# ScalarE-queue DMA transpose within the scratch buffer, added around the x1 row-squares step

A Trainium2 kernel in raw Bass, reviewed for correctness before it was run.

## The reference

~~~python
import math
import jax, jax.numpy as jnp
from jax import lax
import numpy as np
D_MODEL = 2048
BATCH = 1
SEQ = 256
DEPTH = 2
CHUNK = 64
Q_BLOCK = 128
N_A = DEPTH // 2
N_B = DEPTH - N_A
CONV_E = D_MODEL
CONV_WIDTH = 31
DIFF_HEADS = 8
DIFF_HEAD_DIM = 128
DIFF_QK = DIFF_HEADS * 2 * DIFF_HEAD_DIM
DIFF_V = DIFF_HEADS * 2 * DIFF_HEAD_DIM
EPS = 1e-6
def _rms_norm(x, g):
    xf = x.astype(jnp.float32)
    y = xf * lax.rsqrt(jnp.mean(xf * xf, axis=-1, keepdims=True) + EPS)
    return (y * g.astype(jnp.float32)).astype(x.dtype)
def _layer_norm(x, g, b):
    xf = x.astype(jnp.float32)
    mu = jnp.mean(xf, axis=-1, keepdims=True)
    xc = xf - mu
    y = xc * lax.rsqrt(jnp.mean(xc * xc, axis=-1, keepdims=True) + EPS)
    return (y * g.astype(jnp.float32) + b.astype(jnp.float32)).astype(x.dtype)
def _depthwise_causal_conv(y, w, b):
    e = y.shape[-1]
    out = lax.conv_general_dilated(
        y, w.reshape(CONV_WIDTH, 1, e).astype(y.dtype),
        window_strides=(1,), padding=[(CONV_WIDTH - 1, 0)],
        dimension_numbers=("NWC", "WIO", "NWC"), feature_group_count=e)
    return out + b.astype(y.dtype)
def _conformer_layer(x, norm_g, w_in, dw_w, dw_b, ln_g, ln_b, w_out):
    h = _rms_norm(x, norm_g)
    u = h @ w_in
    a, b, z = jnp.split(u, 3, axis=-1)
    y = a * jax.nn.sigmoid(b)
    y = _depthwise_causal_conv(y, dw_w, dw_b)
    y = jax.nn.silu(_layer_norm(y, ln_g, ln_b))
    y = y * jax.nn.silu(z)
    return x + y @ w_out
def _diff_attention(q, k, v, lam):
    bsz, s, h, _, dh = q.shape
    nb = s // Q_BLOCK
    qb = q.reshape(bsz, nb, Q_BLOCK, h, 2, dh).transpose(1, 0, 2, 3, 4, 5)
    key_chunk = jnp.arange(s) // CHUNK
    def block(args):
        q_blk, start = args
        q_chunk = (start + jnp.arange(Q_BLOCK)) // CHUNK
        mask = key_chunk[None, :] <= q_chunk[:, None]
        sc = jnp.einsum("bqhmd,bkhmd->bhmqk", q_blk, k,
                        preferred_element_type=jnp.float32)
        sc = jnp.where(mask, sc, -jnp.inf)
        p = jax.nn.softmax(sc, axis=-1).astype(v.dtype)
        o = jnp.einsum("bhmqk,bkhe->bqhme", p, v)
        return o[:, :, :, 0] - lam * o[:, :, :, 1]
    starts = jnp.arange(nb) * Q_BLOCK
    out = lax.map(block, (qb, starts))
    return out.transpose(1, 0, 2, 3, 4).reshape(bsz, s, h, 2 * dh)
def _diff_layer(x, k, v, norm_g, w_in, q_norm_g, lam_p, subln_g, w_out, layer_idx):
    bsz, s, _ = x.shape
    lam_init = 0.8 - 0.6 * math.exp(-0.3 * (layer_idx - 1))
    h = _rms_norm(x, norm_g)
    u = h @ w_in
    q = u[..., :DIFF_QK].reshape(bsz, s, DIFF_HEADS, 2, DIFF_HEAD_DIM)
    z = u[..., DIFF_QK:]
    q = _rms_norm(q, q_norm_g) * (DIFF_HEAD_DIM ** -0.5)
    lp = lam_p.astype(jnp.float32)
    lam = (jnp.exp(jnp.sum(lp[0] * lp[1])) - jnp.exp(jnp.sum(lp[2] * lp[3]))
           + lam_init).astype(x.dtype)
    o = _diff_attention(q, k, v, lam)
    o = _rms_norm(o, subln_g) * (1.0 - lam_init)
    o = o.reshape(bsz, s, DIFF_V) * jax.nn.silu(z)
    return x + o @ w_out
def first_inputs(seed: int = 0) -> dict:
    key = jax.random.key(seed)
    ks = jax.random.split(key, 20)
    def w(k, shape, fan_in):
        return jax.random.normal(k, shape, jnp.float32) * (fan_in ** -0.5)
    def gain(k, shape):
        return 1.0 + 0.02 * jax.random.normal(k, shape, jnp.float32)
    def bias(k, shape):
        return 0.02 * jax.random.normal(k, shape, jnp.float32)
    return {
        "x": jax.random.normal(ks[0], (BATCH, SEQ, D_MODEL), jnp.float32),
        "a_norm_g": gain(ks[1], (N_A, D_MODEL)),
        "a_w_in": w(ks[2], (N_A, D_MODEL, 3 * CONV_E), D_MODEL),
        "a_dw_w": w(ks[3], (N_A, CONV_WIDTH, CONV_E), CONV_WIDTH),
        "a_dw_b": bias(ks[4], (N_A, CONV_E)),
        "a_ln_g": gain(ks[5], (N_A, CONV_E)),
        "a_ln_b": bias(ks[6], (N_A, CONV_E)),
        "a_w_out": w(ks[7], (N_A, CONV_E, D_MODEL), CONV_E),
        "kv_norm_g": gain(ks[8], (D_MODEL,)),
        "w_kv": w(ks[9], (D_MODEL, DIFF_QK + DIFF_V), D_MODEL),
        "k_norm_g": gain(ks[10], (DIFF_HEAD_DIM,)),
        "b_norm_g": gain(ks[11], (N_B, D_MODEL)),
        "b_w_in": w(ks[12], (N_B, D_MODEL, DIFF_QK + DIFF_V), D_MODEL),
        "b_q_norm_g": gain(ks[13], (N_B, DIFF_HEAD_DIM)),
        "b_lambda": 0.1 * jax.random.normal(ks[14], (N_B, 4, DIFF_HEAD_DIM), jnp.float32),
        "b_subln_g": gain(ks[15], (N_B, 2 * DIFF_HEAD_DIM)),
        "b_w_out": w(ks[16], (N_B, DIFF_V, D_MODEL), DIFF_V),
    }
def first_block(x, a_norm_g, a_w_in, a_dw_w, a_dw_b, a_ln_g, a_ln_b, a_w_out,
              kv_norm_g, w_kv, k_norm_g, b_norm_g, b_w_in, b_q_norm_g,
              b_lambda, b_subln_g, b_w_out):
    bsz, s, _ = x.shape
    k = None
    v = None
    for layer in range(DEPTH):
        if layer < N_A:
            x = _conformer_layer(x, a_norm_g[layer], a_w_in[layer], a_dw_w[layer],
                                 a_dw_b[layer], a_ln_g[layer], a_ln_b[layer],
                                 a_w_out[layer])
        else:
            if layer == N_A:
                kv = _rms_norm(x, kv_norm_g) @ w_kv
                k = _rms_norm(kv[..., :DIFF_QK].reshape(
                    bsz, s, DIFF_HEADS, 2, DIFF_HEAD_DIM), k_norm_g)
                v = kv[..., DIFF_QK:].reshape(bsz, s, DIFF_HEADS, 2 * DIFF_HEAD_DIM)
            j = layer - N_A
            x = _diff_layer(x, k, v, b_norm_g[j], b_w_in[j], b_q_norm_g[j],
                            b_lambda[j], b_subln_g[j], b_w_out[j], layer + 1)
    return x
DEPTH_2 = 1
SB_HEADS = 8
SB_HEAD_DIM = 128
SB_WIDTH = SB_HEADS * SB_HEAD_DIM
MLA_HEADS = 8
MLA_NOPE_DIM = 128
MLA_ROPE_DIM = 64
MLA_QK_DIM = MLA_NOPE_DIM + MLA_ROPE_DIM
MLA_V_DIM = 128
MLA_WIDTH = MLA_HEADS * MLA_V_DIM
Q_LORA_RANK = 512
KV_LORA_RANK = 256
ROPE_THETA = 10000.0
D_MIX = SB_WIDTH + MLA_WIDTH
IN_SPLITS = (SB_WIDTH, SB_WIDTH, SB_WIDTH, SB_WIDTH,
             Q_LORA_RANK, KV_LORA_RANK, MLA_ROPE_DIM, MLA_WIDTH)
D_IN = sum(IN_SPLITS)
def rms_norm(x, w):
    xf = x.astype(jnp.float32)
    y = xf * lax.rsqrt(jnp.mean(xf * xf, axis=-1, keepdims=True) + EPS)
    return (y * w.astype(jnp.float32)).astype(x.dtype)
def rope_tables(positions):
    inv_freq = ROPE_THETA ** (-jnp.arange(0, MLA_ROPE_DIM, 2, dtype=jnp.float32) / MLA_ROPE_DIM)
    ang = positions.astype(jnp.float32)[..., None] * inv_freq
    return jnp.cos(ang), jnp.sin(ang)
def apply_rope(x, cos, sin):
    x1, x2 = jnp.split(x.astype(jnp.float32), 2, axis=-1)
    out = jnp.concatenate([x1 * cos - x2 * sin, x2 * cos + x1 * sin], axis=-1)
    return out.astype(x.dtype)
def to_heads(t, n_heads):
    b, s, _ = t.shape
    return t.reshape(b, s, n_heads, -1).transpose(0, 2, 1, 3)
def from_heads(t):
    b, h, s, d = t.shape
    return t.transpose(0, 2, 1, 3).reshape(b, s, h * d)
def stick_breaking_attention(q, k, v):
    seq, d = q.shape[2], q.shape[3]
    scale = 1.0 / math.sqrt(d)
    outs = []
    for b0 in range(0, seq, Q_BLOCK):
        kl = b0 + Q_BLOCK
        z = jnp.einsum('bhqd,bhkd->bhqk', q[:, :, b0:kl], k[:, :, :kl]).astype(jnp.float32) * scale
        t_idx = b0 + jnp.arange(Q_BLOCK)[:, None]
        s_idx = jnp.arange(kl)[None, :]
        before = s_idx < t_idx
        log_keep = jnp.where(before, jax.nn.log_sigmoid(-z), 0.0)
        later = lax.cumsum(log_keep, axis=3, reverse=True) - log_keep
        a = jnp.where(before, jnp.exp(jax.nn.log_sigmoid(z) + later), 0.0)
        outs.append(jnp.einsum('bhqk,bhkd->bhqd', a.astype(v.dtype), v[:, :, :kl]))
    return jnp.concatenate(outs, axis=2)
def chunk_causal_softmax_attention(q, k, v):
    seq, d = q.shape[2], q.shape[3]
    scale = 1.0 / math.sqrt(d)
    outs = []
    for b0 in range(0, seq, Q_BLOCK):
        kl = b0 + Q_BLOCK
        s_ = jnp.einsum('bhqd,bhkd->bhqk', q[:, :, b0:kl], k[:, :, :kl]).astype(jnp.float32) * scale
        t_chunk = (b0 + jnp.arange(Q_BLOCK))[:, None] // CHUNK
        s_chunk = jnp.arange(kl)[None, :] // CHUNK
        s_ = jnp.where(s_chunk <= t_chunk, s_, -jnp.inf)
        p = jax.nn.softmax(s_, axis=-1)
        outs.append(jnp.einsum('bhqk,bhkd->bhqd', p.astype(v.dtype), v[:, :, :kl]))
    return jnp.concatenate(outs, axis=2)
def hybrid_layer(x, cos, sin, pre_norm_w, w_in, q_norm_w, w_q_up, kv_norm_w, w_kv_up, w_out, post_norm_w):
    b, s, _ = x.shape
    h = rms_norm(x, pre_norm_w)
    proj = h @ w_in
    split_pts = tuple(int(i) for i in np.cumsum(IN_SPLITS)[:-1])
    sb_q, sb_k, sb_v, sb_gate, c_q, c_kv, k_rope, mla_gate = jnp.split(proj, split_pts, axis=-1)
    o_a = from_heads(stick_breaking_attention(to_heads(sb_q, SB_HEADS),
                                              to_heads(sb_k, SB_HEADS),
                                              to_heads(sb_v, SB_HEADS)))
    q_full = (rms_norm(c_q, q_norm_w) @ w_q_up).reshape(b, s, MLA_HEADS, MLA_QK_DIM)
    q_nope, q_rot = jnp.split(q_full, [MLA_NOPE_DIM], axis=-1)
    q_rot = apply_rope(q_rot, cos[:, :, None, :], sin[:, :, None, :])
    kv = (rms_norm(c_kv, kv_norm_w) @ w_kv_up).reshape(b, s, MLA_HEADS, MLA_NOPE_DIM + MLA_V_DIM)
    k_nope, v_mla = jnp.split(kv, [MLA_NOPE_DIM], axis=-1)
    k_rot = apply_rope(k_rope, cos, sin)
    k_rot = jnp.broadcast_to(k_rot[:, :, None, :], (b, s, MLA_HEADS, MLA_ROPE_DIM))
    q_mla = jnp.concatenate([q_nope, q_rot], axis=-1).transpose(0, 2, 1, 3)
    k_mla = jnp.concatenate([k_nope, k_rot], axis=-1).transpose(0, 2, 1, 3)
    o_b = from_heads(chunk_causal_softmax_attention(q_mla, k_mla, v_mla.transpose(0, 2, 1, 3)))
    mixed = jnp.concatenate([o_a * jax.nn.silu(sb_gate), o_b * jax.nn.silu(mla_gate)], axis=-1)
    y = mixed @ w_out
    return x + rms_norm(y, post_norm_w)
def second_inputs(seed: int = 0) -> dict:
    key = jax.random.key(seed)
    ks = jax.random.split(key, 12)
    f32 = jnp.float32
    x = jax.random.normal(ks[0], (BATCH, SEQ, D_MODEL), f32)
    positions = jnp.broadcast_to(jnp.arange(SEQ, dtype=jnp.int32)[None, :], (BATCH, SEQ))
    pre_norm_w = 1.0 + 0.05 * jax.random.normal(ks[1], (DEPTH_2, D_MODEL), f32)
    w_in = jax.random.normal(ks[2], (DEPTH_2, D_MODEL, D_IN), f32) * D_MODEL ** -0.5
    q_norm_w = 1.0 + 0.05 * jax.random.normal(ks[3], (DEPTH_2, Q_LORA_RANK), f32)
    w_q_up = jax.random.normal(ks[4], (DEPTH_2, Q_LORA_RANK, MLA_HEADS * MLA_QK_DIM), f32) * Q_LORA_RANK ** -0.5
    kv_norm_w = 1.0 + 0.05 * jax.random.normal(ks[5], (DEPTH_2, KV_LORA_RANK), f32)
    w_kv_up = jax.random.normal(ks[6], (DEPTH_2, KV_LORA_RANK, MLA_HEADS * (MLA_NOPE_DIM + MLA_V_DIM)), f32) * KV_LORA_RANK ** -0.5
    w_out = jax.random.normal(ks[7], (DEPTH_2, D_MIX, D_MODEL), f32) * D_MIX ** -0.5
    post_norm_w = 1.0 + 0.05 * jax.random.normal(ks[8], (DEPTH_2, D_MODEL), f32)
    return {'x': x, 'positions': positions, 'pre_norm_w': pre_norm_w, 'w_in': w_in,
            'q_norm_w': q_norm_w, 'w_q_up': w_q_up, 'kv_norm_w': kv_norm_w, 'w_kv_up': w_kv_up,
            'w_out': w_out, 'post_norm_w': post_norm_w}
def second_block(x, positions, pre_norm_w, w_in, q_norm_w, w_q_up, kv_norm_w, w_kv_up, w_out, post_norm_w):
    cos, sin = rope_tables(positions)
    for i in range(DEPTH_2):
        x = hybrid_layer(x, cos, sin, pre_norm_w[i], w_in[i], q_norm_w[i], w_q_up[i],
                         kv_norm_w[i], w_kv_up[i], w_out[i], post_norm_w[i])
    return x
def setup_inputs(seed=0):
    out = dict(first_inputs(seed))
    for name, value in second_inputs(seed + 1).items():
        if name != "x":
            out[name + "_2"] = value
    return out
def reference(
    x, a_norm_g, a_w_in, a_dw_w, a_dw_b, a_ln_g, a_ln_b, a_w_out, kv_norm_g, w_kv, k_norm_g,
    b_norm_g, b_w_in, b_q_norm_g, b_lambda, b_subln_g, b_w_out, positions_2, pre_norm_w_2,
    w_in_2, q_norm_w_2, w_q_up_2, kv_norm_w_2, w_kv_up_2, w_out_2, post_norm_w_2,
):
    x = first_block(
        x, a_norm_g, a_w_in, a_dw_w, a_dw_b, a_ln_g, a_ln_b, a_w_out, kv_norm_g, w_kv, k_norm_g,
        b_norm_g, b_w_in, b_q_norm_g, b_lambda, b_subln_g, b_w_out,
    )
    return second_block(
        x, positions_2, pre_norm_w_2, w_in_2, q_norm_w_2, w_q_up_2, kv_norm_w_2, w_kv_up_2,
        w_out_2, post_norm_w_2,
    )
_drawn_inputs = setup_inputs
def setup_inputs(seed=0):
    import zlib
    import numpy as np
    out = dict(_drawn_inputs(seed))
    spreads = {}
    factors = {'a_norm_g': 3.519,
     'a_ln_g': 4.238,
     'a_ln_b': 4.827,
     'kv_norm_g': 4.303,
     'k_norm_g': 5.376,
     'b_norm_g': 4.44,
     'b_q_norm_g': 5.962,
     'b_lambda': 4.225,
     'b_subln_g': 21.717,
     'q_norm_w_2': 30.462,
     'kv_norm_w_2': 19.667,
     'pre_norm_w_2': 2.962,
     'post_norm_w_2': 49.4}
    for name, (base, spread) in spreads.items():
        noise = np.random.default_rng([zlib.crc32(name.encode()), seed]).standard_normal(out[name].shape)
        drawn = base * np.exp(spread * noise) if base else spread * noise
        out[name] = __import__('jax').numpy.asarray(drawn.astype(out[name].dtype))
    for name, factor in factors.items():
        out[name] = (out[name] * factor).astype(out[name].dtype)
    return out
~~~

## The kernel before

This version passed the check below.

Parts that the change does not touch are left out, as marked.

~~~python
import math
import numpy as np
import concourse.bass as bass
from concourse import mybir
from contextlib import ExitStack
F32 = mybir.dt.float32
F32R = mybir.dt.float32r
ACT = mybir.ActivationFunctionType
ALU = mybir.AluOpType
AX = mybir.AxisListType
P = 128
SEQ = 256
TT = SEQ // P
D = 2048
KT = D // P
NC = 512
TAPS = 31
PAD = TAPS - 1
EPS = 1e-6
DH = 128
ROT = 64
HEADS = 8
LAM_INIT = 0.8 - 0.6 * math.exp(-0.3 * (2 - 1))
MASKED = -2.0 ** 100
ROPE_THETA = 10000.0
UP = list(range(KT))
CHUNKS = []
# ... lines 28 to 43 left out
C_Z, C_OUT, C_K, C_V, C_Q, C_ZB, C_OUTB = 8, 12, 16, 20, 24, 28, 32
C_CQ, C_CKV, C_QR, C_QN, C_KN, C_VN, C_SBQ, C_SBK, C_SBV, C_MG, C_SG, C_OUT2 = 36, 37, 38, 39, 41, 43, 45, 47, 49, 51, 53, 55
TURNED = set(range(C_QN, C_VN))
BY_HEADS = {C_QR: (DH + ROT, ROT)}
BY_HEADS.update({c: (DH + ROT, DH) for c in range(C_QN, C_KN)})
BY_HEADS.update({c: (2 * DH, DH) for c in range(C_KN, C_SBQ)})
NCH = len(CHUNKS)
UNITS = [(c, i) for c in range(NCH) for i in range(len(CHUNKS[c][3]) // 2)]
# ... lines 52 to 56 left out
DONE = [max(u for u, (c, _) in enumerate(UNITS) if c == n) + 1 for n in range(NCH)]
JUST_DONE = {u: c for c, u in enumerate(DONE)}
FIRST = [next(u for u, (c, _) in enumerate(UNITS) if c == n) for n in range(NCH)] + [len(UNITS)]
NU = len(UNITS)
RAW, RAW_WIDE, PARTS = 4, 6, 3
WIDE_FROM, WIDE_TO = 16, 100
RAW_SLOT = [u % (RAW_WIDE if WIDE_FROM <= u < WIDE_TO else RAW) for u in range(NU)]
LOADS = [2 if c in BY_HEADS else 1 for c, _ in UNITS]
RAW_LOADED = [16 * sum(LOADS[v] for v in range(u + 1) if RAW_SLOT[v] == RAW_SLOT[u]) for u in range(NU)]
RAW_PREV = [max([v for v in range(max(0, u - 8), u) if RAW_SLOT[v] == RAW_SLOT[u]], default=None) for u in range(NU)]
AHEAD = PARTS - 1
LAST = FIRST[NCH - 1]
KEPT = [LAST + s for s in range(4, 8)]
PARTS_WIDE, WIDE_SPLIT = 5, range(15, 105)
PART_SLOT = [u % (PARTS_WIDE if u in WIDE_SPLIT else PARTS) for u in range(NU)]
PART_PREV = [max([v for v in range(max(0, u - 10), u) if PART_SLOT[v] == PART_SLOT[u]], default=None) for u in range(NU)]
SPLIT_AT = [v - AHEAD - min((max(v - WIDE_SPLIT[PARTS - 1], 0) + 1) // 2, PARTS_WIDE - PARTS) * (v in WIDE_SPLIT) for v in range(NU + PARTS_WIDE)]
# ... lines 74 to 77 left out
CONV_FROM = [19, 35, 51, 67]
POOL_FROM, POOL_TO = 18, 92
LO_BY_POOL = [POOL_FROM <= u < POOL_TO for u in range(NU)]
LO_READY = [("w_lo_pool" if LO_BY_POOL[u] else "w_lo_ready", LO_BY_POOL[:u + 1].count(LO_BY_POOL[u])) for u in range(NU)]
PAIRS, SUMS, ADDENDS = [6, 6, 6, 7], 5, 3
PAIR_FROM = [sum(PAIRS[:j]) for j in range(5)]
SOLO_TAPS, PAIR_TAPS = [], []
# ... lines 85 to 89 left out
CONV_TO = 92
ACT_LEAD, DVE_LEAD, PAIR_LAG = -15, 30, 5
PE_ROOM = {u: 27 + 9 * (u % 16 == 3) + 9 * (u in (40, 56, 72, 88)) for u in range(16, CONV_TO + 4)}
ACT_ELSE = {u: 10 + {0: 12, 4: 10, 8: 12}.get(u % 16, 0) for u in range(16, CONV_TO)}
DVE_ELSE = {u: (0 if LO_BY_POOL[u + AHEAD] else 12) + {0: 12, 9: 12}.get(u % 16, 0) for u in range(16, CONV_TO)}
CONV_OPS = {u: [] for u in range(CONV_FROM[0], CONV_TO)}
PAIRS_AT = {u: [] for u in range(CONV_FROM[0], CONV_TO)}
STATS_AT = []
# ... lines 98 to 130 left out
MOMENTS_AT = STATS_AT[3]
NORM_AT = [MOMENTS_AT + at for at in (2, 3, 9, 12)]
Z_EVAC_AT = [73, 80, 89, 96]
Z_AT = [93, 96, 101, 103]
ROPE_AT = FIRST[C_V] + 6
DIFF_FROM, DIFF_STEP = FIRST[C_ZB] - 8, 5
MLA_FROM, MLA_STEP = FIRST[C_SBQ] + 3, 5
SB_FROM, SB_STEP = FIRST[C_MG], 4
Z2_AT = [FIRST[C_ZB] + at for at in (10, 20, 25, 32)]
GATE_AT = [FIRST[C_ZB] + at for at in (11, 12, 21, 22, 26, 27, 33, 35)]
OG_AT = [FIRST[C_ZB] + at for at in (14, 24, 29, 37)]
QU_AT = [FIRST[C_QN + 1] + 1, FIRST[C_KN]]
CKV_AT = FIRST[C_QR] + 3
HG_AT = {"mg": [FIRST[C_MG + 1] + 5, FIRST[C_SG] + 5], "sg": [FIRST[C_SG + 1] + 5, FIRST[C_OUT2] + 4]}
EVENTS = [(n, "lo") for n in ("x0", "x0b", "x1", "x2", "x3")] + [(f"y{j}", "copy") for j in range(4)]
# ... lines 146 to 153 left out
X_AT = [None, 3, 5, 7]
X_LOAD_AT = [None, 4, 5, 6]
X0B_LOAD_AT, X0B_AT, HALVED = 2, 1, 3
N_SMALL = 15
SMALL_AT, TABLES_AT = 4, 13
SQUARES_AT = (6, 8)
WARM_FIRST, WARM_NEXT = 6, 4
T_EVENTS = [(n, k) for n, k in EVENTS if k != "kept"]
T_NO = {n: i for i, (n, _) in enumerate(T_EVENTS)}
LO_NO = {n: i for i, n in enumerate([n for n, k in EVENTS if k != "copy"])}
MUL_NO = {n: i for i, n in enumerate([n for n, k in EVENTS if k == "mul"])}
COPY_NO = {n: i for i, n in enumerate([n for n, k in EVENTS if k == "copy"])}
RS = [("x", 2), ("ln", 2), ("x1", 2)] + [(f"k{j}", 8) for j in range(4)] + [(f"q{j}", 8) for j in range(3)]
RS += [("o0", 2), ("q3", 8)] + [(f"o{h}", 2) for h in range(1, HEADS)] + [("x2", 2), ("cq", 2), ("ckv", 2)]
RS_NO = {n: i for i, (n, _) in enumerate(RS)}
SS_NO = {n: i for i, n in enumerate([n for n, _ in RS if n not in ("x", "ln")])}
BY_DVE = set(range(C_OUT, C_V)) | set(range(C_Q, C_ZB)) | set(range(C_OUTB, C_CQ)) | set(range(C_OUT2, NCH))
ROWS = {}
# ... lines 172 to 175 left out
NROWS = sum(k for _, k in ROWS.values())
PI_A = 6.28125
PI_B = float(np.float32(np.round((2 * math.pi - PI_A) * 2 ** 20) / 2 ** 20))
PI_C = 2 * math.pi - PI_A - PI_B
ROUND = 12582912.0
PI_LOW = 3.1415925
SEMS = """x0_loaded x0b_loaded x1_loaded x2_loaded x3_loaded gain_loaded rows_loaded pos_rows_ready post_gain_loaded out_stored
# ... lines 183 to 195 left out
def hybrid_program(nc, t, out):
    with ExitStack() as ctx:
        def sb(name, shape, dt=F32):
            return ctx.enter_context(nc.sbuf_tensor(name, shape, dt))
        S = {n: ctx.enter_context(nc.semaphore(n)) for n in SEMS}
        x_res = sb("x_res", [P, TT, D])
        with nc.sbuf_tensor("tap_products", [P, SUMS + ADDENDS, 4, SEQ], F32) as tap_products:
# ... lines 203 to 207 left out
        with nc.sbuf_tensor("w_raw", [P, RAW_WIDE, 2 * NC], F32) as w_raw:
# ... lines 209 to 221 left out
        with nc.sbuf_tensor("keep", [P, 2, 384], F32R) as keep:
# ... lines 223 to 226 left out
        with nc.sbuf_tensor("conv_room", [P, KT * (PAD + 2 * SEQ + TAPS) + 2 * SEQ + 4 * P], F32):
            with nc.sbuf_tensor("w_more", [P, 4, 2 * NC], F32R) as w_more:
                pass
        aux = sb("aux", [P, 14592])
        PS = ctx.enter_context(nc.psum_tensor("PS", [P, 8, NC], F32))
# ... lines 232 to 255 left out
        qu_tmp = heads_out[:, 2:4, :, :].rearrange("p a b c -> p a (b c)")
        junk = heads_out[:, :, :, :].rearrange("p a b c -> p (a b c)")
        cursor = [0]
        def small(n):
# ... lines 260 to 274 left out
        pos_f = gains[:, NROWS:NROWS + TT]
        pos_rows_i = probs_t[0:TT, 2 * P:3 * P].bitcast(mybir.dt.int32)
        flat_work = work[:, :, :].rearrange("p a b -> p (a b)")
        lam_rows, pos_rows, table_rows = flat_work[:, 0:4 * P], flat_work[0:TT, 4 * P:5 * P], flat_work[:, 5 * P:6 * P]
# ... lines 279 to 299 left out
        def sb_weight(h):
            return junk[:, 384 * (h % 2):384 * (h % 2) + 384]
        def early_tile(i):
            return PS[:, 4 + i % 2, 0:SEQ]
# ... lines 304 to 315 left out
        def _(sp):
# ... lines 317 to 324 left out
            def small_loads():
                for name, (r, n) in ROWS.items():
# ... lines 327 to 330 left out
                    yield table_rows[r:r + n, :], src.rearrange("(r c) -> r c", c=P)
                yield junk[0:KT, 0:D], t["a_dw_w"][0, 0:KT, :]
                yield junk[KT:2 * KT, 0:D], t["a_dw_w"][0, TAPS - KT:TAPS, :]
                yield lam_rows, t["b_lambda"].rearrange("o a d -> o (a d)").to_broadcast([P, 4 * DH])
                yield pos_rows_i, t["positions_2"][0, :].rearrange("(t p) -> t p", p=P)
# ... lines 336 to 417 left out
        def _(act):
# ... lines 419 to 423 left out
            EXP_LN, SILU, SIGMOID = "natural_log_exp_and_others", "silu_and_others", "sigmoid_and_others"
# ... lines 425 to 429 left out
            act.dma_start(table_rows[0:KT, :], t["a_norm_g"][0, :].rearrange("(r c) -> r c", c=P))\
                .then_inc(S["gain_loaded"], 16)
            def split(u):
                if u >= NU:
# ... lines 434 to 461 left out
            def squares_of_rows(name, tok):
                ins = nc.scalar.activation(junk, x_res[:, tok, :], ACT.Square,
                                           accum_out=root[name]["ss"][:, tok:tok + 1])
                if tok == 0:
# ... lines 466 to 477 left out
            def squares_of_output(c, j):
                for tok in range(TT):
                    if c == NCH - 1:
                        act.wait_ge(S["units_done"], NU) if tok else act.wait_ge(S["tok0_done"], 1)
                    nc.scalar.activation(junk[:, tok * NC:(tok + 1) * NC],
                                         chunk_bank(c, tok), ACT.Square,
                                         accum_out=y_sums[:, 4 * tok + j:4 * tok + j + 1])\
                        .then_inc(S["y_squared"], 1)
                    if c == NCH - 1:
# ... lines 487 to 491 left out
                        nc.scalar.activation(r["y"], r["ln"], ACT.Exp, scale=-0.5).then_inc(S["post_guess"], 1)
            def evacuate(c, dst, func, scale, w=None, last=True):
                if func in (ACT.Silu, ACT.Sigmoid):
                    want(SILU if func == ACT.Silu else SIGMOID)
# ... lines 496 to 501 left out
                return ins
            def copy_pairs(name, dst, scale, n=2):
                transposed(act, name)
                for i in range(n):
                    ins = nc.scalar.activation(dst(i), bank_pair(i), ACT.Copy, scale=scale)
                ins.then_inc(S["t_copied"], 1)
            def stage_at(i):
                return lambda tok: stage[:, i, tok, :]
            def z_stage(j):
                return stage_at(j) if j < 2 else lambda tok: z_late[:, 2 * (j - 2) + tok, :]
            r_x, r_x1, r_x2 = root["x"]["r"], root["x1"]["r"], root["x2"]["r"]
            want(EXP_LN)
            act.wait_ge(S["gain_full"], 1)
            nc.scalar.activation(gains[:, 0:KT], PS[:, 6, 0:KT], ACT.Copy).then_inc(S["gain_ready"], 1)
            act.wait_ge(S["gain_ready"], 1)
            act.wait_ge(S["x0_half"], 1)
            nc.scalar.activation(act_hi("A", 0), early_tile(0), ACT.Copy, scale=gain("a_norm_g", 0))
            hi_parts("x0", "A", 0, "a_norm_g", tiles=(1,), src=early_tile)
            split(0)
            split(1)
            hi_parts("x0b", "A", 0, "a_norm_g", tiles=(2, 3), src=early_tile)
            for u, (c, s) in enumerate(UNITS):
                h, b = divmod(u - MLA_FROM, MLA_STEP)
                if 0 <= h < HEADS:
                    if b == 0:
                        act.wait_ge(S["m_negmax"], h + 1)
                        for tok, (f, e) in enumerate(((0, 128), (128, 384))):
                            ins = nc.scalar.activation(work[:, h % 2, f:e], PS[:, 6, f:e], ACT.Exp,
                                                       bias=neg_max[:, tok:tok + 1],
                                                       accum_out=sums[:, tok:tok + 1])
                        ins.then_inc(S["m_exp"], 1)
                    if b == 2:
                        act.wait_ge(S["m_pt"], h + 1)
                        nc.scalar.activation(probs_t[:, :], PS[:, 7, 0:384], ACT.Copy)\
                            .then_inc(S["m_pt_copied"], 1)
                    if b == 3:
                        act.wait_ge(S["m_out"], h + 1)
                        nc.scalar.activation(qn_t[:, h, :], PS[:, 6, 0:SEQ], ACT.Copy)\
                            .then_inc(S["m_out_copied"], 1)
                h, b = divmod(u - DIFF_FROM, DIFF_STEP)
                if 0 <= h < HEADS:
                    if b == 3:
                        act.wait_ge(S["d_pt"], h + 1)
                        nc.scalar.activation(probs_t[:, :], PS[:, 6, 0:384], ACT.Copy)\
                            .then_inc(S["d_pt_copied"], 1)
                if u in X_AT:
                    j = X_AT.index(u)
                    hi_parts(f"x{j}", "A", 4 * j, "a_norm_g")
                for v in splits_at(u):
                    split(v)
                if u == TABLES_AT:
                    act.wait_ge(S["tables_full"], 1)
                    nc.scalar.activation(gains[:, KT:NROWS + TT], PS[:, 6, KT:NROWS + TT], ACT.Copy)
                    both = PS[:, 7, :].rearrange("p (k n) -> p k n", k=KT)
                    nc.scalar.activation(taps[:, :, 0:KT], both[:, :, 0:KT], ACT.Copy)
                    nc.scalar.activation(taps[:, :, KT:TAPS], both[:, :, 2 * KT + KT - TAPS:2 * KT], ACT.Copy)\
                        .then_inc(S["tables_ready"], 1)
                    act.wait_ge(S["tables_ready"], 1)
                if u in SQUARES_AT:
                    tok = SQUARES_AT.index(u)
                    if tok == 0:
                        for n in ("x0", "x0b", "x1", "x2", "x3"):
                            act.wait_ge(S[f"{n}_loaded"], 16)
                    nc.scalar.activation(conv[:, 8 * tok:8 * tok + 8, :].rearrange("p a b -> p (a b)"),
                                         x_res[:, tok, :], ACT.Square,
                                         accum_out=root["x"]["ss"][:, tok:tok + 1])\
                        .then_inc(S["x_squared"], 1)
                if u == SQUARES_AT[1]:
                    guess("x")
                if u == SQUARES_AT[1] + 1:
                    want(SIGMOID)
                if u == ROPE_AT + 3:
                    want(EXP_LN)
                    act.wait_ge(S["lam_in"], 1)
                    nc.scalar.activation(lam_exps, lam_sums, ACT.Exp).then_inc(S["lam_exp"], 1)
                    act.wait_ge(S["angle_ready"], 1)
                    nc.scalar.activation(rope[:, 2, :, :], rope[:, 0, :, :], ACT.Sin)
                    nc.scalar.activation(rope[:, 3, :, :], rope[:, 0, :, :], ACT.Sin, scale=0.5)\
                        .then_inc(S["sines_ready"], 1)
                    table[0] = None
                done = JUST_DONE.get(u, C_Z)
                if done < C_Z and done % 2 == 0:
                    j = done // 2
                    act.wait_ge(S["x_scale_ready"], 1)
                    if j:
                        act.wait_ge(S["y_ready"], j)
                    evacuate(done, stage_at(0), ACT.Copy, r_x)
                if done < C_Z and done % 2:
                    j = done // 2
                    if j:
                        transposed(act, f"y{j - 1}")
                    ins = evacuate(done, lambda tok: chunk_bank(done, tok), ACT.Sigmoid, r_x, last=False)
                    ins.then_inc(S["sig_ready"], 1)
                if s == 3 and 2 <= c <= C_Z and c % 2 == 0:
                    j = c // 2 - 1
                    copy_pairs(f"y{j}", lambda i: y_pad[:, 4 * j + 2 * i:4 * j + 2 * i + 2, PAD:PAD + SEQ], 1.0)
                if u == MOMENTS_AT - 2:
                    want(EXP_LN)
                if u == MOMENTS_AT:
                    guess("ln")
                    want(SILU)
                if u == MOMENTS_AT + 2:
                    act.wait_ge(S["moments_full"], 1)
                    nc.scalar.activation(moments.rearrange("p a b -> p (a b)"), PS[:, 6, :], ACT.Copy)\
                        .then_inc(S["moments_ready"], 1)
                if u - 1 in NORM_AT:
                    j = NORM_AT.index(u - 1)
                    want(SILU)
                    act.wait_ge(S["normed"], j + 1)
                    for k in range(4 * j, 4 * j + 4):
                        ins = nc.scalar.activation(conv[:, k, :], conv[:, k, :], ACT.Silu,
                                                   scale=gain("a_ln_g", k), bias=gain("a_ln_b", k))
                    ins.then_inc(S["silu_ready"], 1)
                if u in Z_EVAC_AT:
                    j = Z_EVAC_AT.index(u)
                    if j == 0:
                        act.wait_ge(S["y_ready"], 4)
                    if j == 1:
                        transposed(act, "y3")
                    if j == 2:
                        act.wait_ge(S["conv_ready"], 3)
                    evacuate(C_Z + j, z_stage(j), ACT.Silu, r_x)
                if u - 1 in Z_AT:
                    j = Z_AT.index(u - 1)
                    for i in range(2):
                        act.wait_ge(S["t_multiplied"], MUL_NO[f"z{j}"] * 2 + i + 1)
                        ins = nc.scalar.activation(hi["B"][:, 4 * j + 2 * i:4 * j + 2 * i + 2, :],
                                                   conv[:, 4 * j + 2 * i:4 * j + 2 * i + 2, :], ACT.Copy)
                        ins.then_inc(S["t_hi_ready"], 1)
                if C_OUT <= JUST_DONE.get(u - 2, 0) < C_K:
                    j = JUST_DONE[u - 2] - C_OUT
                    transposed(act, f"w{j}")
                    for i in range(2):
                        ins = nc.scalar.activation(x1_t[:, 4 * j + 2 * i:4 * j + 2 * i + 2, :], bank_pair(i),
                                                   ACT.Copy)
                    ins.then_inc(S["x1_kept"], 1)
                    hi_parts(f"w{j}", "A", 4 * j, "kv_norm_g")
                if u == FIRST[C_K] + 2:
                    act.wait_ge(S["x1_ready"], 4)
                    squares_of_rows("x1", 0)
                if u == FIRST[C_K] + 5:
                    squares_of_rows("x1", 1)
                if u == FIRST[C_K] + 6:
                    guess("x1")
                if s == 4 and C_K <= c < C_V:
                    j = c - C_K
                    act.wait_ge(S["x1_kept"], j + 1)
                    for k in range(4 * j, 4 * j + 4):
                        ins = nc.scalar.activation(act_hi("B", k), x1_t[:, k, :], ACT.Copy,
                                                   scale=gain("b_norm_g", k))
                        if k % 2:
                            ins.then_inc(S["t_hi_ready"], 1)
                for m, c0, dst, scale in (("k", C_K, k_t, 1.0), ("q", C_Q, q_t, qk_gain)):
                    if s == 0 and c0 < c <= c0 + 4:
                        j = c - c0 - 1
                        chunk_done(act, c - 1)
                        if j >= 2:
                            transposed(act, f"{m}{j - 2}")
                        elif m == "k" and j == 0:
                            transposed(act, "z3")
                            act.wait_ge(S["x1_scale_ready"], 1)
                        elif m == "q":
                            transposed(act, f"k{j + 2}")
                        for tok in range(TT):
                            ins = nc.scalar.activation(stage[:, j % 2, tok, :], chunk_bank(c - 1, tok),
                                                       ACT.Square, scale=r_x1[:, tok:tok + 1])
                        ins.then_inc(S["sumsq_ready"], 1)
                    if s == 1 and c0 < c <= c0 + 4:
                        guess(f"{m}{c - c0 - 1}")
                    if s == 3 and c0 < c <= c0 + 4:
                        j = c - c0 - 1
                        copy_pairs(f"{m}{j}", lambda i: dst[:, 4 * j + 2 * i:4 * j + 2 * i + 2, :], scale)
                if s == 0 and C_V < c <= C_V + 4:
                    j = c - C_V - 1
                    evacuate(c - 1, lambda tok: vals[:, tok, j * NC:(j + 1) * NC], ACT.Copy, r_x1)
                h, b = divmod(u - DIFF_FROM, DIFF_STEP)
                if 0 <= h < HEADS:
                    if b == 1:
                        want(EXP_LN)
                        act.wait_ge(S["d_negmax"], h + 1)
                        for m in range(2):
                            for tok, (f, e) in enumerate(((0, 128), (128, 384))):
                                i = 2 * m + tok
                                ins = nc.scalar.activation(work[:, m, f:e], PS[:, 6 + m, f:e], ACT.Exp,
                                                           bias=neg_max[:, i:i + 1],
                                                           accum_out=sums[:, i:i + 1])
                        ins.then_inc(S["d_exp"], 1)
                h, b = divmod(u - DIFF_FROM - DIFF_STEP, DIFF_STEP)
                if 0 <= h < HEADS and b == 0:
                    act.wait_ge(S["on_ready"], h + 1)
                    for tok in range(TT):
                        ins = nc.scalar.activation(o_squares[:, tok, :], heads_out[:, h % 4, tok, :],
                                                   ACT.Square, accum_out=root[f"o{h}"]["ss"][:, tok:tok + 1])
                    ins.then_inc(S["sumsq_ready"], 1)
                if 0 <= h < HEADS and b == 1:
                    guess(f"o{h}")
                if u in Z2_AT:
                    j = Z2_AT.index(u)
                    if j < 2:
                        transposed(act, f"q{j + 2}")
                    else:
                        act.wait_ge(S["d_gated"], 2 * (j - 1))
                    evacuate(C_ZB + j, stage_at(j % 2), ACT.Silu, r_x1)
                    want(EXP_LN)
                if u in OG_AT:
                    j = OG_AT.index(u)
                    transposed(act, f"og{j}")
                    for i in range(4):
                        ins = nc.scalar.activation(act_hi("A", 4 * j + i), bank_pair(i // 2)[:, i % 2, :],
                                                   ACT.Copy, scale=sub_gain[:, i % 2:i % 2 + 1])
                        if i % 2:
                            ins.then_inc(S["t_hi_ready"], 1)
                if C_OUTB <= JUST_DONE.get(u - 2, 0) < C_CQ:
                    j = JUST_DONE[u - 2] - C_OUTB
                    hi_parts(f"v{j}", "B", 4 * j, "pre_norm_w_2")
                if u == FIRST[C_CQ] + 2:
                    act.wait_ge(S["x2_ready"], 4)
                    squares_of_rows("x2", 0)
                if u == FIRST[C_CQ] + 5:
                    squares_of_rows("x2", 1)
                if u == FIRST[C_CQ] + 6:
                    guess("x2")
                if u == FIRST[C_CKV]:
                    chunk_done(act, C_CQ)
                    act.wait_ge(S["x2_scale_ready"], 1)
                    squares_of_chunk(C_CQ, 512, "cq", r_x2)
                if u == FIRST[C_CKV] + 1:
                    guess("cq")
                if u == FIRST[C_CKV] + 2:
                    act.wait_ge(S["cq_scaled"], 1)
                    evacuate(C_CQ, stage_at(0), ACT.Copy, cq_scale)
                if u == FIRST[C_CKV] + 4:
                    hi_parts("cq", "A", 0, "q_norm_w_2")
                if u == FIRST[C_QR]:
                    chunk_done(act, C_CKV)
                    squares_of_chunk(C_CKV, 256, "ckv", r_x2)
                    for tok in range(TT):
                        ins = nc.scalar.activation(stage[:, 1, tok, 256:320],
                                                   PS[:, 2 * (C_CKV % 2) + tok, 256:320], ACT.Copy,
                                                   scale=r_x2[:, tok:tok + 1])
                    ins.then_inc(S["kr_staged"], 1)
                    evacuate(C_CKV, lambda tok: stage[:, 1, tok, 0:256], ACT.Copy, None, w=256)
                if u == FIRST[C_QR] + 1:
                    guess("ckv")
                if u == FIRST[C_QN]:
                    chunk_done(act, C_QR)
                    for tok in range(TT):
                        ins = nc.scalar.activation(qu_stage[:, tok, :], chunk_bank(C_QR, tok), ACT.Copy)
                    ins.then_inc(S["chunk_read_act"], 1)
                if u == CKV_AT:
                    transposed(act, "ckv")
                    nc.scalar.activation(kr_t[0:ROT, :], PS[0:ROT, 5, 0:SEQ], ACT.Copy)
                    for i in range(2):
                        ins = nc.scalar.activation(act_hi("A", 4 + i), bank_pair(0)[:, i, :],
                                                   ACT.Copy, scale=gain("kv_norm_w_2", i))
                    ins.then_inc(S["t_hi_ready"], 1)
                for j in range(2):
                    if u == QU_AT[j]:
                        transposed(act, f"qu{j}")
                        if j == 0:
                            act.wait_ge(S["rope_padded"], 1)
                        for i in range(2):
                            ins = nc.scalar.activation(qr_t[0:ROT, 4 * j + 2 * i:4 * j + 2 * i + 2, :],
                                                       bank_pair(i)[0:ROT], ACT.Copy, scale=float(192 ** -0.5))
                        ins.then_inc(S["t_copied"], 1)
                if s == 0 and c - 1 in TURNED:
                    j = c - 1 - C_QN
                    dst, scale = (qn_t, float(192 ** -0.5)) if j < 2 else (kn_t, 1.0)
                    chunk_done(act, c - 1)
                    for i in range(2):
                        at = 4 * (j % 2) + 2 * i
                        ins = nc.scalar.activation(dst[:, at:at + 2, :],
                                                   chunk_bank(c - 1, i).rearrange("p (h n) -> p h n", h=2), ACT.Copy,
                                                   scale=scale)
                    ins.then_inc(S["chunk_read_act"], 1)
                if s == 0 and C_VN < c <= C_SBQ:
                    j = c - C_VN - 1
                    evacuate(c - 1, lambda tok: v_mla[:, tok, j * NC:(j + 1) * NC], ACT.Copy, None)
                for m, c0, dst, scale in (("sq", C_SBQ, sq_t, float(DH ** -0.5)), ("sk", C_SBK, sk_t, 1.0)):
                    if s == 0 and c0 < c <= c0 + 2:
                        j = c - c0 - 1
# ... lines 783 to 850 left out
        def _(dve):
            n_chain = [0]
            V = nc.vector
# ... lines 854 to 888 left out
            def gated_parts(name, src, k_src, which, k0, gate_ready):
# ... lines 890 to 899 left out
                ins.then_inc(S["lo_ready"], 1)
            def variance(name, scale, wait=True):
                if wait:
                    dve.wait_ge(S["sumsq_ready"], SS_NO[name] + 1)
# ... lines 904 to 1036 left out
            for u, (c, s) in enumerate(UNITS):
                h, b = divmod(u - DIFF_FROM, DIFF_STEP)
                if 0 <= h < HEADS:
                    if b == 0:
                        dve.wait_ge(S["d_scores"], h + 1)
                        hidden = PS[0:64, 6:8, 0:3 * P].rearrange("p m (b n) -> p m b n", n=P)[:, :, 0:3:2, 64:P]
                        link(V.memset(hidden, MASKED))
                        V.reduce_max(neg_max[:, 0:4:2], PS[:, 6:8, 0:128], AX.X, negate=True)
                        V.reduce_max(neg_max[:, 1:4:2], PS[:, 6:8, 128:384], AX.X, negate=True)\
                            .then_inc(S["d_negmax"], 1)
                    if b == 2:
# ... lines 1048 to 1065 left out
                if 0 <= h < HEADS:
                    if b == 0:
                        dve.wait_ge(S["m_scores"], h + 1)
                        V.reduce_max(neg_max[:, 0:1], PS[:, 6, 0:128], AX.X, negate=True)
                        V.reduce_max(neg_max[:, 1:2], PS[:, 6, 128:384], AX.X, negate=True)\
                            .then_inc(S["m_negmax"], 1)
                    if b == 1:
# ... lines 1073 to 1276 left out
        def _(pe):
            T = nc.tensor
# ... lines 1279 to 1403 left out
            def warm(n):
                for _ in range(n):
                    T.matmul(PS[:, 7, 0:P], ones[:, :], ones[:, :], start=True, stop=True)
            pe.wait_ge(S["ones_ready"], 1)
            warm(WARM_FIRST)
            pe.wait_ge(S["ident_ready"], 1)
            pe.wait_ge(S["gain_loaded"], 16)
            T.transpose(PS[:, 6, 0:KT], table_rows[0:KT, :], ident[0:KT, 0:KT]).then_inc(S["gain_full"], 1)
            pe.wait_ge(S["x0_loaded"], 16)
# ... lines 1413 to 1415 left out
            for u, (c, s) in enumerate(UNITS):
# ... lines 1417 to 1425 left out
                if u == TABLES_AT:
# ... lines 1427 to 1432 left out
                    for k in range(KT):
                        ins = T.transpose(PS[:, 7, k * 32:(k + 1) * 32], junk[0:32, k * P:(k + 1) * P],
                                          ident[0:32, 0:32])
                    ins.then_inc(S["tables_full"], 1)
# ... lines 1437 to 1453 left out
                if u == MOMENTS_AT + 2:
                    pe.wait_ge(S["diag_ready"], 1)
                    for i in range(4):
                        ins = T.matmul(PS[:, 6, i * P:(i + 1) * P], ones[:, :], diag[:, i, :],
                                       start=True, stop=True)
                    ins.then_inc(S["moments_full"], 1)
                if u in Z_AT:
# ... lines 1461 to 1475 left out
                if 0 <= h < HEADS:
# ... lines 1477 to 1489 left out
                    if b == 4:
                        pe.wait_ge(S["d_pt_copied"], h + 1)
                        v0, v1 = (vals[:, i, 256 * h:256 * h + 256] for i in range(2))
                        T.matmul(PS[:, 7, 0:256], probs_t[:, 0:P], v0, start=True, stop=True)
                        T.matmul(PS[:, 7, 256:512], probs_t[:, P:2 * P], v0, start=True, stop=False)
                        T.matmul(PS[:, 7, 256:512], probs_t[:, 2 * P:3 * P], v1, start=False, stop=True)\
                            .then_inc(S["d_out"], 1)
                if u in OG_AT:
# ... lines 1498 to 1542 left out
                if 0 <= h < HEADS:
# ... lines 1544 to 1557 left out
                    if b == 3:
                        pe.wait_ge(S["m_pt_copied"], h + 1)
                        T.matmul(PS[:, 6, 0:SEQ], v_mla[:, 0, h * DH:(h + 1) * DH], probs_t[:, 0:SEQ],
                                 start=True, stop=False)
                        T.matmul(PS[:, 6, P:SEQ], v_mla[:, 1, h * DH:(h + 1) * DH], probs_t[:, SEQ:384],
                                 start=False, stop=True).then_inc(S["m_out"], 1)
                h, b = divmod(u - SB_FROM, SB_STEP)
                if 0 <= h < HEADS:
                    if b == 0:
                        if h:
                            pe.wait_ge(S["s_log"], h)
                        else:
                            pe.wait_ge(S["m_out_copied"], HEADS)
                        T.matmul(PS[:, 6, 0:SEQ], sk_t[:, h, 0:P], sq_t[:, h, :], start=True, stop=True)
                        T.matmul(PS[:, 6, SEQ:384], sk_t[:, h, P:SEQ], sq_t[:, h, P:SEQ], start=True, stop=True)\
                            .then_inc(S["s_scores"], 1)
                    if b == 2:
                        pe.wait_ge(S["s_keep_hi"], h + 1)
                        if h:
                            pe.wait_ge(S["s_out_copied"], h)
                        T.matmul(PS[:, 7, 0:384], after[:, :], keep_hi, start=True, stop=False)
                        T.matmul(PS[:, 7, P:SEQ], neg_ones[:, :], keep_hi[:, SEQ:384], start=False, stop=False)
                        pe.wait_ge(S["s_keep_lo"], h + 1)
                        T.matmul(PS[:, 7, 0:384], after[:, :], keep_lo, start=False, stop=False)
                        T.matmul(PS[:, 7, P:SEQ], neg_ones[:, :], keep_lo[:, SEQ:384], start=False, stop=True)\
                            .then_inc(S["s_later"], 1)
                h, b = divmod(u - SB_FROM - SB_STEP, SB_STEP)
                if 0 <= h < HEADS and b == 1:
# ... lines 1586 to 1588 left out
                    T.matmul(PS[:, 7, 0:SEQ], v_sb[:, 0, h * DH:(h + 1) * DH], w[:, 0:SEQ],
                             start=True, stop=False)
                    T.matmul(PS[:, 7, P:SEQ], v_sb[:, 1, h * DH:(h + 1) * DH], w[:, SEQ:384],
                             start=False, stop=True).then_inc(S["s_out"], 1)
                if u < HALVED:
                    first_products(u)
# ... lines 1595 to 1600 left out
            for u in KEPT:
                products(u, toks=(1,))
            T.matmul(PS[:, 4, :], ident[:, :], x_res[:, 1, 3 * NC:4 * NC], start=True, stop=False)
            pe.wait_ge(S["last_scaled"], 2)
            pe.wait_ge(S["last_diag"], 1)
            T.matmul(PS[:, 4, :], last_diag, yw[:, 1, 3 * NC:4 * NC], start=False, stop=True).then_inc(S["last_full"], 1)
B_CHUNKS = {1, 3, 5, 7}
def acts_up_to(c):
# ... lines 1609 to 1625 left out
_INS = ["x", "a_norm_g", "a_w_in", "a_dw_w", "a_dw_b", "a_ln_g", "a_ln_b", "a_w_out", "kv_norm_g", "w_kv",
# ... lines 1627 to 1629 left out
def kernel(**inputs):
    import numpy as _np
    import concourse.bacc as _bacc
    from concourse import mybir as _mybir
    from concourse.bass_utils import run_bass_kernel_spmd as _run
    nc = _bacc.Bacc("TRN2", target_bir_lowering=False, num_devices=1)
    arrays, tensors = {}, {}
    for name in _INS:
# ... lines 1638 to 1641 left out
        tensors[name] = nc.dram_tensor(f"in_{name}", a.shape, _mybir.dt.from_np(a.dtype),
                                       kind="ExternalInput").ap()
    out = nc.dram_tensor("out_y", (1, SEQ, D), _mybir.dt.float32, kind="ExternalOutput").ap()
# ... lines 1645 to 1648 left out
~~~

## The change

After the first token tile's row squares for the x1 normalisation, the ACT queue issues a hardware DMA transpose inside the scratch view `junk`. It moves a 128×128 block of 2-byte elements from columns 256 onward to the start of the same buffer. The data is viewed as `uint16` to meet the crossbar's element size, and the transfer goes through a hardware descriptor queue. Completion is counted on the existing `gain_loaded` semaphore, so no new semaphore is needed.

~~~diff
--- before.py
+++ after.py
@@ -638,8 +638,10 @@
                     hi_parts(f"w{j}", "A", 4 * j, "kv_norm_g")
                 if u == FIRST[C_K] + 2:
                     act.wait_ge(S["x1_ready"], 4)
                     squares_of_rows("x1", 0)
+                    act.dma_start(junk[:, 0:256].bitcast(mybir.dt.uint16)[:, 0:128], junk[:, 256:512].bitcast(mybir.dt.uint16)[:, 0:128], transpose=True)\
+                        .then_inc(S["gain_loaded"], 16)
                 if u == FIRST[C_K] + 5:
                     squares_of_rows("x1", 1)
                 if u == FIRST[C_K] + 6:
                     guess("x1")
~~~

## The check

The check is the build for the chip, then a run in the instruction-level simulator with its race detector on. The run must end, and the outputs must be finite and agree with the reference within bounds. The ways it can end:

A. it passes
B. a data race: two accesses to the same memory (SBUF, PSUM or DRAM) that nothing orders, a PSUM bank conflict among them
C. a semaphore race: a wait that different increments can meet, or an increment or clear that is not ordered with a wait and can change what the wait sees
D. deadlock or hang: instructions wait on each other for ever, whether the build finds the cycle, the simulator stops, or the run times out
E. NaN or inf turns up in an output or on the way
F. wrong values: finite, but they differ from the reference by more than the check allows
G. a read of memory that was never written or still holds another tile's data, or an access out of bounds
H. the build refuses the kernel: no space, an operand or instruction that the hardware rules do not allow, or a check of the builder such as low-precision accumulation
I. the chip stops the program with an error

## The review, before the run

The change adds one DMA per run. The branch `if u == FIRST[C_K] + 2` is taken once, at about u = 130 if every earlier chunk has 8 units.

**Shapes and bytes.** `junk` is the flat view of `heads_out`, 2048 fp32 columns, since `squares_of_rows` writes a whole row of `x_res` into it. `junk[:, 0:256].bitcast(uint16)[:, 0:128]` covers bytes 0–255 of each partition, which is fp32 columns 0–63. The source `junk[:, 256:512]...[:, 0:128]` covers bytes 1024–1279, which is columns 256–319. The two do not overlap and stay inside the tensor. Both are 128×128.

**Build rules.** The Trainium skill's page "DMA: Bandwidth & Descriptors" restricts the transpose to HWDGE, an SBUF destination, 2-byte elements and partitions in multiples of 16. `act.dma_start` is HWDGE and the other terms hold. Two residual risks remain: the page names only bf16 and fp16 as 2-byte types, and the narrowing bitcast must widen the last dimension. No other DMA transpose appears in the visible code, so no second crossbar stream is seen.

**Semaphore `gain_loaded`.** The first +16 comes from the gain load at the start of the ACT stream. The visible consumer is `pe.wait_ge(S["gain_loaded"], 16)`, followed by the transpose that increments `gain_full`. ACT passes `act.wait_ge(S["gain_full"], 1)` long before u = 130. The second +16 therefore cannot meet PE's wait, and the count ends at 32. Nothing visible waits for 32. This is not a hang, but the completion signal has no consumer.

**Write before the DMA.** The line just above is `squares_of_rows("x1", 0)`. Its activation writes all of `junk`, columns 0–2047, including the 64 source columns and the 64 destination columns. The DMA follows on the same sequencer with no wait on a semaphore that the activation increments. Program order only means the activation was dispatched. A 2048-element activation needs roughly 2 µs at one element per cycle at 1.2 GHz, while HWDGE's first byte comes after about 0.6 µs. The DMA can read columns 256–319 and write columns 0–63 while the activation is still storing. The preceding `act.wait_ge(S["x1_ready"], 4)` covers the input `x_res`, not this output. Part of `squares_of_rows` is not shown, so a completion wait there cannot be excluded, but the old code had no reason for one.

**Write after the DMA.** At `u == FIRST[C_K] + 5`, `squares_of_rows("x1", 1)` writes all of `junk` again. That overwrites the DMA's source and its destination. Ordering it would need something like `act.wait_ge(S["gain_loaded"], 32)`, and no such line stands between them. Three units of weight work separate the two in time, but no happens-before edge does. This holds even if the hidden lines order the first pair.

**Later users.** The differential attention's `heads_out`, `squares_of_output` and `sb_weight` also use these bytes. None of them visibly waits for the transfer.

**Values.** The block written is scratch. The x1 sums go to `root["x1"]["ss"]` through `accum_out`, and the elementwise squares are thrown away. If the DMA lands in time, the numbers are unchanged. NaN and wrong values are unlikely, and an output comparison alone would not show the fault. The source was written by earlier full-row uses of `junk`, so an unwritten read is unlikely.

**PSUM.** The change touches no bank.

The place that deserves least trust is the DMA's two unordered sides on `junk`: the activation before it and the activation three units after it. The race detector is on, and a DMA beside an engine write with no semaphore edge is what it looks for. Only a build refusal of the transpose or bitcast would come earlier.

Chances: A 6%, B 77%, C 2%, D 1%, E 1%, F 1%, G 1%, H 10%, I 1%.

Forecast: B

## The result

The version failed with a data race.

~~~text
RaceCondition: Single-core race (core 0)
WRITE(heads_out) without proper synchronization with prior op READ(heads_out) that updates gain_loaded to 32, but this WRITE only waited on gain_loaded >= 16. The prior op is SDMA packets on HWDGE queue of Activation (qActDynamicHW) engines 0,1,2,3,4,5,6,7,8,9,10,11,12,13,14,15 (#1 on engine 0).
Prior Instruction I-2051 : ACT DmaTransposeAnt wait:S[act_chain]>=3 out=[dt.uint16@heads_out_set:[[4096, 128], [1, 128]]] in=[dt.uint16@heads_out_set+512:[[4096, 128], [1, 128]]] tile_src_rows=16 tile_src_cols=128  update:S[gain_loaded]+=16
Current Instruction I-2066 : ACT Activation out=[dt.float32@heads_out_set:[[2048, 128], [1, 2048]], dt.float32@st_set+25:[[1024, 128], [1, 1]]] in=[dt.float32@x_res_set+2048:[[4096, 128], [1, 2048]], 0, 1, 0] func=ActivationFunctionType.Square  update:S[sumsq_ready]++1
~~~

## Why

**The fault.** The added lines start a DMA that works inside `junk`:

`act.dma_start(junk[:, 0:256].bitcast(mybir.dt.uint16)[:, 0:128], junk[:, 256:512].bitcast(mybir.dt.uint16)[:, 0:128], transpose=True)`

No later line shown waits for it. At `u == FIRST[C_K] + 5`, `squares_of_rows("x1", 1)` overwrites the whole of `junk`.

**The two instructions in the message.** The prior one reads `heads_out_set+512` as uint16. Offset 512 in 2-byte elements is byte 1024, which is fp32 column 256 of `junk`, so it is the added transpose.

The current one is a Square whose input starts at `x_res_set+2048`. `D` is 2048, so that is token tile 1 of `x_res`. Its output covers 2048 fp32 columns of `heads_out`, and it increments `sumsq_ready`. It is therefore the Square of `squares_of_rows("x1", 1)`. It writes bytes 1024–1279 of each partition, which the DMA reads.

**The semaphore arithmetic.** The load of `a_norm_g` takes `gain_loaded` to 16 and the transpose takes it to 32. From the lines shown, ACT knows only of 16, and that indirectly:

- PE passes `pe.wait_ge(S["gain_loaded"], 16)` and increments `gain_full`.
- ACT passes `act.wait_ge(S["gain_full"], 1)` before the unit loop.

This matches "only waited on gain_loaded >= 16". Only the full increment shows that the transfer is finished. Both instructions come from ACT's stream, but the transfer itself runs on the SDMA engines, so program order does not hold the Square back.

The same Square also writes columns 0–63, the DMA's destination. That overlap has the same gap, although the message names only the read.

**The earlier side.** The first Square also writes all of `junk`, just before the transpose. The message shows the transpose carrying `wait:S[act_chain]>=3`. The added lines contain no such wait, so it comes from lines left out, most likely those under `if tok == 0:`. What raises that semaphore is not printed. The likely reading is that it orders the first Square before the transpose, since the report names the later pair.

**Unrelated.** No PE wait shown can be met by the second increment, since PE's wait for 16 was passed before ACT entered the unit loop. The dtype and the shape did not stop the build.

**Repair, not run.** No repair is shown. The smallest change is to remove the two added lines, which gives back the version that passed. No line shown depends on the block that the DMA writes.

If the transfer is to stay, `act.wait_ge(S["gain_loaded"], 32)` directly before `squares_of_rows("x1", 1)` would order both its read and its write before that Square. For that pair this would be a cure and not only a silenced check, because at 32 the whole transfer has landed.

**Not settled.** The report stops at one pair. Whether other users of `heads_out` would have been flagged after such a wait is not shown. Nor does the run show whether the output values would have agreed.

## On a chip

The ordering gap exists on a chip too: the Trainium skill's page "DMA: Bandwidth & Descriptors" says that only the full completion count shows a DMA's data has landed. Visible harm looks unlikely from the code, because both Squares leave only discarded squares in `junk` and the sums go out through `accum_out`. A transfer late enough to land on live `heads_out` data would corrupt it, and no chip run or timing is shown.

## The review in hindsight

The forecast was right, and the paragraph "Write after the DMA" decided it. It named `squares_of_rows("x1", 1)` as the unordered overwrite, named `act.wait_ge(S["gain_loaded"], 32)` as the missing wait, and added that this "holds even if the hidden lines order the first pair". The tool reported exactly that pair.

There is a real flaw in "Write before the DMA". The review wrote that "the old code had no reason for one", meaning a completion wait after the first Square. The printed lines gave a possible reason: `squares_of_rows` is called for tokens 0 and 1, and both calls write all of `junk`, so the old code already had a write after a write there. The printed `if tok == 0:` also hinted at special handling after the first Square. The message then showed the transpose carrying `wait:S[act_chain]>=3`. The review counted that side as unordered, yet it is probably ordered.

## What to carry to other kernels

When a DMA is added on the ACT queue over scratch memory, find the next compute instruction that writes its source as well as the next one that uses its destination, and demand a wait for the full completion count before each. Being issued from the same engine's queue is not such a wait. When the DMA reuses a semaphore, add up the count it reaches and look for a wait at that value: here the count rose to 32 while the flagged write had waited only for 16. Scratch whose values nobody uses can still be raced on, and the race detector reported such a race here.
